# A hybrid convolution and sparse-attention layer with a Strassen-type feed-forward block

A Trainium2 kernel in Tile, and a series of changes to it. Each change is traced through the code, then its result is given.

The kernel runs one layer over 512 tokens of width 2048: modulated norms, convolution and attention branches, output projections, a squared-ReLU feed-forward block and a final norm. Products are mostly taken from high and low parts split by helpers such as `hilo`, `split` or `tsplit`, and the feed-forward block forms seven block products in place of eight. Its intermediate goes through the DRAM tiles `gd`; it is loaded back for `seven` and `four`, which accumulate the result in the eight `xt` tiles. Jobs queued in `waiting` apply the gate and the residual to parts of `xt` and add squares into columns of `ssum`, and `finish` scales and stores each row group. Python cycles name the buffers, and tracked accesses to each tile order the engines and the DMA queues.

## The inputs

The reference program's inputs, by name, type and shape:

~~~text
x: float32 [1, 512, 2048]
c: float32 [1, 2048]
w_ada: float32 [1, 2048, 12288]
b_ada: float32 [1, 12288]
norm1_g: float32 [1, 2048]
w_in: float32 [1, 2048, 5656]
conv_w: float32 [1, 3, 1024]
conv_b: float32 [1, 1024]
cmp_pe_k: float32 [1, 32, 128]
cmp_pe_v: float32 [1, 32, 128]
cmp_w1_k: float32 [1, 4096, 256]
cmp_w2_k: float32 [1, 256, 128]
cmp_w1_v: float32 [1, 4096, 256]
cmp_w2_v: float32 [1, 256, 128]
gnorm_conv_g: float32 [1, 1024]
gnorm_attn_g: float32 [1, 1024]
w_out: float32 [1, 2048, 2048]
norm2_g: float32 [1, 2048]
w_ff1: float32 [1, 2048, 8192]
w_ff2: float32 [1, 8192, 2048]
normf_g: float32 [2048]
~~~

## The kernel

This version passes the check below. Parts that the changes do not touch are left out, as marked.

~~~python
import math
from itertools import cycle
from contextlib import ExitStack
import concourse.bass as bass
import concourse.tile as tile
from concourse import mybir
from concourse._compat import with_exitstack
F32 = mybir.dt.float32
F32R = mybir.dt.float32r
BF16 = mybir.dt.bfloat16
AF = mybir.ActivationFunctionType
OP = mybir.AluOpType
AX = mybir.AxisListType
P = 128
T = 512
D = 2048
NK = D // P
HD = 128
NG = 2
NR = 4
NQ = T // P
NCMP = (T - 32) // 16 + 1
EPS = 1e-6
NEG = -1e30
SCALE = HD ** -0.5
BLOB = 1072
SLOT = 1024
NMAIN = 29
NSIDE = 7
NWA = 8
NBANK = 6
NLATE = 14
NATT = 3
NGATE = 6
NWARM = 3
SLACK = 4.0
MARGIN = 6.0
FAST = 378e3
V_BADA, V_N1, V_CW, V_CB, V_GC, V_GA, V_N2, V_C, V_ID, V_END = \
    0, 96, 112, 136, 144, 152, 160, 176, 192, 320
C_COS, C_SIN, C_MASK, C_CMASK, C_ROW, C_END = 0, 512, 1024, 1152, 1280, 1281
M_SH1, M_SC1, M_G1, M_SH2, M_SC2, M_G2 = range(6)
W_A, W_F, W_V, W_T = 64, 128, 134, 256
def weave(ap, m):
    names = " ".join("xyz"[:len(ap.shape) - 2])
    return ap.rearrange(f"p {names} (a b i) -> p {names} a i b", b=2, i=m)
def plainly(ap, m):
    names = " ".join("xyz"[:len(ap.shape) - 2])
    return ap.rearrange(f"p {names} (a i b) -> p {names} a i b", b=2, i=m)
def by_block(ap, pattern="p (r b i) -> p r i b"):
    return ap.rearrange(pattern, b=2, i=W_A)
class Order:
    RATE = 340e3
# ... lines 54 to 67 left out
        def __init__(self, order, name, real):
            self.order, self.name, self.real = order, name, real
        def __getattr__(self, op):
            def record(*args, **kw):
                self.order.record(self.name, op, getattr(self.real, op), args, kw)
            return record
    @staticmethod
    def extent(ap):
        pat = list(ap.ap)
        if ap.space == bass.MemoryType.DRAM:
            return ap.name, ap.offset, ap.offset + sum((n - 1) * abs(s) for s, n in pat)
        if ap.space == bass.MemoryType.PSUM:
            return ap.name, 0, T
        lo = ap.offset % pat[0][0] if pat[0][0] else ap.offset
        return ap.name, lo, lo + sum((n - 1) * abs(s) for s, n in pat[1:])
    @staticmethod
    def width(ap):
        n = 1
        for _, c in list(ap.ap)[1:]:
            n *= c
        return n
# ... lines 89 to 159 left out
    def keep(self, tile):
        self.kept.add(tile.name)
    def emit(self):
# ... lines 163 to 181 left out
        for _, i in sorted(best[1]):
            ins = self.tc.keep_in_program_order(nodes[i].call())
            if nodes[i].born:
                if prev is not None:
                    self.tc.add_manual_dep(
# ... lines 187 to 277 left out
def hybrid_layer(ctx: ExitStack, tc: tile.TileContext, a, out):
    nc = tc.nc
    PSUM = bass.MemoryType.PSUM
    consts = ctx.enter_context(tc.tile_pool(name="consts", bufs=1))
    small = ctx.enter_context(tc.tile_pool(name="small", bufs=4))
    mainp = ctx.enter_context(tc.tile_pool(name="mainp", bufs=NMAIN))
    dram = ctx.enter_context(tc.tile_pool(name="dram", bufs=1, space=bass.MemoryType.DRAM))
    front = ExitStack()
    attc = front.enter_context(tc.tile_pool(name="attc", bufs=1))
    stage = front.enter_context(tc.tile_pool(name="stage", bufs=2))
    def slot(dtype=F32, name="m"):
        return mainp.tile([P, SLOT], dtype, name=name, tag="m")
    def pair(dtype=F32, name="m"):
        return slot(dtype, name)[:, :2 * T].rearrange("p (a b) -> p a b", a=2)
# ... lines 292 to 295 left out
    ts = [small.tile([P, T], F32, name="t", tag="t", bufs=5) for _ in range(5)]
    scr, temps = ts[0].bitcast(BF16), cycle(ts[1:])
    accums = cycle([small.tile([P, T], F32, name="sacc", tag="acc2k", bufs=2) for _ in range(2)])
    wraw = cycle([stage.tile([P, BLOB + 16], F32, name="raw", bufs=3) for _ in range(3)])
    whl = cycle([[stage.tile([P, BLOB + 16], F32R, name=n) for n in ("wh", "wl")] for _ in range(2)])
    accs = cycle([small.tile([P, 2], F32, name="acc") for _ in range(4)])
    def temp(shape=(P, T), dtype=F32, name=None):
        t = next(temps)[:, :math.prod(shape[1:])].bitcast(dtype)
        if len(shape) == 4:
            return t.rearrange("p (a b c) -> p a b c", b=shape[2], c=shape[3])
        return t if len(shape) == 2 else t.rearrange("p (a b) -> p a b", b=shape[2])
    def accum(name=None):
        return next(accums)
    class lane:
        def __init__(self, n):
            self.n = n
        def __enter__(self):
            self.n, order.lane = order.lane, self.n
        def __exit__(self, *_):
            order.lane = self.n
    class floating:
        def __enter__(self):
            order.loose = True
        def __exit__(self, *_):
            order.loose = False
    def weights(src, cols=1024, spare=False):
        raw = next(wraw)[:, :cols]
        nc.sync.dma_start(out=raw, in_=src)
        wh, wl = (slot(F32R, name="sw") for _ in range(2)) if spare else next(whl)
        wh, wl = wh[:, :cols], wl[:, :cols]
        nc.scalar.activation(wh, raw, AF.Copy)
        nc.vector.tensor_tensor(out=wl, in0=raw, in1=wh.bitcast(F32), op=OP.subtract)
        return wh, wl
    def split(dst, src):
        nc.scalar.activation(dst[:, 0], src, AF.Copy)
        nc.vector.tensor_tensor(out=dst[:, 1], in0=src, in1=dst[:, 0].bitcast(F32), op=OP.subtract)
    def mm3_low(ps, lh, ll, rh, rl, start, stop):
        nc.tensor.matmul(ps, lh, rl, start=start, stop=False)
        nc.tensor.matmul(ps, lh, rh, start=False, stop=False)
        nc.tensor.matmul(ps, ll, rh, start=False, stop=stop)
    def mm3(ps, lh, ll, rh, rl, start, stop, more=False, m=0):
        if m:
            ps, rh, rl = plainly(ps, m), weave(rh, m), weave(rl, m)
        nc.tensor.matmul(ps, lh, rh, start=start, stop=False, skip_group_check=more)
        nc.tensor.matmul(ps, lh, rl, start=False, stop=False, skip_group_check=more)
        nc.tensor.matmul(ps, ll, rh, start=False, stop=stop, skip_group_check=more)
    vec = consts.tile([P, V_END], F32, name="vec")
# ... lines 343 to 350 left out
    attc_cst = attc.tile([P, 320], F32, name="cst")
# ... lines 352 to 357 left out
    ones = consts.tile([P, P], F32, name="ones")
    nc.vector.memset(ones, 1.0)
    eps = consts.tile([P, 1], F32, name="eps")
    nc.vector.memset(eps, EPS)
    mod = consts.tile([P, 96], F32, name="mod")
    aff = consts.tile([P, 2 * NK], F32, name="aff")
    cs = [pair(name="cs") for _ in range(2)]
    sc = small.tile([P, NK], F32, name="sc", bufs=1)
# ... lines 366 to 370 left out
    nc.scalar.activation(small.tile([P, 1], F32, name="junk", bufs=1), th[:, 0:1], AF.Sqrt, scale=0.0, bias=eps)
# ... lines 372 to 375 left out
    def dot(w, i, acc, n, c=None, t=None):
        nc.vector.tensor_tensor_reduce(out=scr if t is None else t, in0=w,
                                       in1=(cs if c is None else c)[i].rearrange("p a b -> p (a b)"), scale=1.0,
                                       scalar=acc[:, 0:1] if i else vec[:, V_BADA + n:V_BADA + n + 1],
                                       op0=OP.mult, op1=OP.add,
                                       accum_out=mod[:, n:n + 1] if i else acc[:, 0:1])
# ... lines 382 to 391 left out
    def col(which, k):
        return mod[:, which * NK + k:which * NK + k + 1]
    def row_norm(bank, square, width, dst, t0=0, t1=NQ):
        total = bank()
        for t in range(t0, t1):
            nc.tensor.matmul(total[:, t:t + 1], square[:, t * P:(t + 1) * P], ones[:, 0:1],
                             start=True, stop=True)
        return row_bcast(bank, total[:, t0:t1], width, dst[:, t0 * P:t1 * P])
    def row_bcast(bank, total, width, dst):
        n = total.shape[-1]
        rs = small.tile([P, NQ], F32, name="rs", bufs=3)[:, :n]
        nc.scalar.activation(rs, total, AF.Sqrt, scale=1.0 / width, bias=eps)
        nc.vector.reciprocal(rs, rs)
        ps = spread(bank, rs)
        if dst is not None:
            nc.scalar.activation(dst, ps[:, :n * P], AF.Copy)
        return ps
    def spread(bank, v):
        ps = bank()
        for n in range(v.shape[-1]):
            nc.tensor.matmul(ps[:, n * P:(n + 1) * P], v[:, n:n + 1].to_broadcast([P, P]), ident,
                             start=True, stop=True)
        return ps
    def modulate(x, k, which, sh):
        t = temp(name="tmod")[:, :x.shape[-1]]
        nc.scalar.activation(t, x, AF.Identity, scale=aff[:, which * NK + k:which * NK + k + 1],
                                 bias=col(sh, k))
        return t
    def scale_col(which, k, sc, g):
        nc.vector.scalar_tensor_tensor(out=aff[:, which * NK + k:which * NK + k + 1], in0=col(sc, k),
                                           scalar=1.0, in1=vec[:, g + k:g + k + 1], op0=OP.add, op1=OP.mult)
    proj = ExitStack()
    side = proj.enter_context(tc.tile_pool(name="side", bufs=NSIDE, reuse_waits="tile"))
    psp = proj.enter_context(tc.tile_pool(name="psp", bufs=8, space=PSUM))
    banks = cycle([psp.tile([P, T], F32, name="ps") for _ in range(8)])
    def bank():
        return next(banks)
# ... lines 429 to 431 left out
    def busy(x):
        nc.tensor.matmul(idle[:, :x.shape[-1]], ident, x, start=True, stop=True)
# ... lines 434 to 458 left out
    csd = [dram.tile([P, 2, T], F32, name=f"csd{i}") for i in range(2)]
# ... lines 460 to 465 left out
    def tokens(k, r):
        x = xs[k // 2][:, k % 2]
        if k < 3:
            nc.vector.scalar_tensor_tensor(out=x, in0=r, scalar=aff[:, k:k + 1], in1=x, op0=OP.mult, op1=OP.mult)
            h = side.tile([P, 2, T], F32R, name="h")
# ... lines 471 to 473 left out
        h = side.tile([P, 2, T], F32R, name="h") if k < NSIDE else pair(F32R, name="h_m")
# ... lines 475 to 477 left out
    def low(h, t, sh=None):
        if sh is None:
            nc.vector.tensor_tensor(out=h[:, 1], in0=t, in1=h[:, 0].bitcast(F32), op=OP.subtract)
        else:
            nc.vector.scalar_tensor_tensor(out=h[:, 1], in0=t, scalar=sh, in1=h[:, 0].bitcast(F32), op0=OP.add,
                                               op1=OP.subtract)
        hs.append(h)
    def rope(dst, ps, turned=False):
# ... lines 486 to 497 left out
        yield 0.65
    def rope_split(dst, ps, scale):
        t = temp(name="rs2")
        yield from rope(t, ps, True)
        nc.scalar.activation(dst[:, 0], t, AF.Copy, scale=scale)
        yield 0.0
        nc.vector.scalar_tensor_tensor(out=dst[:, 1], in0=t, scalar=scale, in1=dst[:, 0].bitcast(F32),
                                           op0=OP.mult, op1=OP.subtract)
        yield 0.65
    kc, kwin = [], []
    kslc = [attc.tile([P, 2, 32 + T], F32R, name=f"kslc{g}") for g in range(NG)]
# ... lines 509 to 540 left out
    def blob(s):
        return weights(a[steps[s][0]][steps[s][1]])
# ... lines 543 to 549 left out
    nc.scalar.activation(small.tile([P, 1], F32, name="junk", bufs=1), eps, AF.Tanh)
# ... lines 551 to 618 left out
    def other():
        return next(others)
# ... lines 621 to 646 left out
    def tick():
        if background:
            try:
                with lane(-1):
                    next(background[0])
            except StopIteration:
                background.pop(0)
    def project(src, tiles):
        ps = bank()
        for half in range(2):
# ... lines 657 to 664 left out
    vcmp = attc.tile([P, NG, 2, P], F32R, name="vcmp")
# ... lines 666 to 668 left out
    attc.tile([P, 56], F32, name="fill")
# ... lines 670 to 775 left out
    gates = attc.tile([P, NQ, NG, NR, 3], F32, name="gates")
    vv, vps = {}, []
    def gate(g, t):
        return gates[:, t, g].rearrange("p r b -> p (r b)")
    def open_gate(g, t):
        nc.vector.tensor_scalar(gate(g, t), gate(g, t), 1.0, 0.5, op0=OP.add, op1=OP.mult)
    def hold(g, t, src):
        if t % 2 == 0:
            vps.append(pair(F32R, name="vv").rearrange("p h (t c) -> p h t c", t=2))
        vv[g, t] = vps[-1][:, :, t % 2]
        split(vv[g, t], src[:, :256])
    def values(g):
        pv = [both[i] for i in (4, 6, 7, 5)] if g else [bank() for _ in range(NQ)]
        for n, blk in enumerate(range(4) if g == 0 else (2, 3, 1, 0)):
# ... lines 790 to 799 left out
            if g == 0 and blk == 1:
                with floating():
                    row_norm(other, sacc, 1024, rc)
                    nc.scalar.activation(small.tile([P, 1], F32, name="junk", bufs=1), rc[:, 0:1], AF.Tanh)
# ... lines 804 to 815 left out
    def head(n):
        q = pair(F32R, name="q")
        for _ in rope_split(q, raws[n], SCALE):
            pass
        qs.append(q)
    def mixed(j):
        y = ys[j // 2][:, j % 2]
        nc.vector.scalar_tensor_tensor(out=y, in0=y, scalar=vec[:, V_GC + j:V_GC + j + 1], in1=rc,
                                       op0=OP.mult, op1=OP.mult)
        m = pair(F32R, name="mix")
        split(m, y)
        mix.append(m)
    def heads(g):
        for n in range(g * NR, g * NR + NR):
            head(n)
            yield
    def between():
        yield from heads(0)
        for j in range(8):
            mixed(j)
            if j % 2:
                yield
# ... lines 838 to 871 left out
    pa = att.enter_context(tc.tile_pool(name="pa", bufs=8, reuse_waits="tile"))
    pss = att.enter_context(tc.tile_pool(name="pss", bufs=3, space=PSUM, reuse_waits="tile"))
    psw = att.enter_context(tc.tile_pool(name="psw", bufs=2, space=PSUM, reuse_waits="tile"))
    psv = att.enter_context(tc.tile_pool(name="psv", bufs=1, space=PSUM, reuse_waits="tile"))
    pst = att.enter_context(tc.tile_pool(name="pst", bufs=2, space=PSUM, reuse_waits="tile"))
    ssq = attc.tile([P, NG, NQ], F32, name="ssq")
# ... lines 878 to 884 left out
    pws = cycle([psw.tile([P, T], F32, name="pw") for _ in range(2)])
    scores = cycle([pss.tile([P, T], F32, name="s") for _ in range(3)])
    turned = cycle([pst.tile([P, T], F32, name="pt") for _ in range(2)])
    pvs = cycle([psv.tile([P, T], F32, name="pv")])
    ps_ = cycle([pa.tile([P, T], F32, name="p") for _ in range(8)])
    tts = cycle([pa.tile([P, 2, T], F32R, name="tt", bufs=3) for _ in range(3)])
    pcs = cycle([attc.tile([P, NR + 3, 32], F32, name="pc", bufs=2) for _ in range(2)])
    srs = cycle([attc.tile([P, P], F32, name="sr")])
    cols4 = {n: cycle([small.tile([P, NR], F32, name=n) for _ in range(4)]) for n in ("nm", "sm", "cf")}
# ... lines 894 to 909 left out
    def attention(g, qb):
        L = (qb + 1) * P
# ... lines 912 to 1018 left out
    tot = small.tile([P, NQ], F32, name="tot", bufs=1)
# ... lines 1020 to 1043 left out
    ffp = ffn.enter_context(tc.tile_pool(name="ffp", bufs=2, reuse_waits="tile"))
    psf = ffn.enter_context(tc.tile_pool(name="psf", bufs=8, space=PSUM, reuse_waits="tile"))
    HT = T // 2
    rw = cycle([ffp.tile([P, 1024], F32, name="rw", bufs=6) for _ in range(6)])
    ffp.tile([P, 48], F32, name="skip", bufs=1)
    gt = cycle([ffp.tile([P, 2, 2, HT], F32R, name="gt", bufs=3) for _ in range(3)])
    raw12 = cycle([ffp.tile([P, 1024], F32, name="gt", bufs=3) for _ in range(3)])
    gb = cycle([ffp.tile([P, 2, HT], F32R, name="gb", bufs=1)])
    p1s = cycle([ffp.tile([P, HT], F32, name="p1", bufs=3) for _ in range(3)])
    sg = {t: cycle([ffp.tile([P, 1024], d, name="sg", bufs=2) for _ in range(2)])
          for t, d in (("first", F32R), ("sums", F32))}
    hl = cycle([ffp.tile([P, n], F32R, name=f"hl{n}", bufs=b) for n, b in ((2176, 2), (2128, 1))
                for _ in range(b)])
    banks = cycle([psf.tile([P, T], F32, name="pf") for _ in range(8)])
    LO, HI = slice(0, HT), slice(HT, T)
    halves = (LO, HI)
    whole = slice(0, T)
    def bankf():
        return next(banks)
    def raw_blob(src):
        raw = next(rw)
        nc.sync.dma_start(out=raw, in_=src)
        return raw
    def hl_tile(lo=0):
        t = next(hl)
        return t[:, lo:lo + 1024], t[:, lo + 1024:lo + 2048]
    def hl_split():
        t = next(hl)
        return [bass.AP(tensor=t.tensor, offset=t.offset + o, ap=[t.ap[0], [528, 2], [1, 512]]) for o in (0, 1088)]
    def columns(w, k):
        return w[:, k * P:(k + 1) * P] if len(w.shape) == 2 else w[:, k // 4, k % 4 * P:(k % 4 + 1) * P]
    def hilo(dst, src, minus=False):
        if len(dst[0].shape) == 3:
            src = src.rearrange("p (a b) -> p a b", a=2)
        if minus:
            nc.scalar.activation(dst[0], src, AF.Copy, scale=-1.0)
            nc.vector.scalar_tensor_tensor(out=dst[1], in0=src, scalar=-1.0, in1=dst[0].bitcast(F32),
                                           op0=OP.mult, op1=OP.subtract)
        else:
            nc.scalar.activation(dst[0], src, AF.Copy)
            nc.vector.tensor_tensor(out=dst[1], in0=src, in1=dst[0].bitcast(F32), op=OP.subtract)
        return dst
    def square_into(sacc, xm, c, first):
        def like(v):
            return v if len(xm.shape) == 2 else v.rearrange("p (c t) -> p c t", c=2)
        if first:
            nc.scalar.activation(like(sacc[:, c]), xm, AF.Square)
        else:
            sq = temp(name="sq")[:, c]
            nc.scalar.activation(like(sq), xm, AF.Square)
            nc.vector.tensor_tensor(out=sacc[:, c], in0=sacc[:, c], in1=sq, op=OP.add)
    def residual(ps, m, c):
        xm = x1[m // 4 * 2 + m % 2][:, :, m // 2 % 2]
        if c == whole:
            ps = ps.rearrange("p (c t) -> p c t", c=2)
        else:
            xm = xm[:, int(c != LO)]
        nc.vector.scalar_tensor_tensor(out=xm, in0=ps, scalar=col(M_G1, m), in1=xm,
                                       op0=OP.mult, op1=OP.add)
        square_into(sacc, xm, c, m == 0)
    late_ada(len(behind), 4, nc.sync)
    x1d = [dram.tile([P, 2, 2, HT], F32, name=f"x1d{i}") for i in range(NK // 2)]
    sacc = accum()
    pm = [bankf() for _ in range(8)]
    for k in range(8):
        wh, wl = oa[k] if k < 2 else hilo(hl_tile(16), raw_blob(a["w_oa"][k]))
        for i in range(8):
            s = slice(i * P, (i + 1) * P)
            mm3(pm[i], wh[:, s], wl[:, s], mixa[k][:, 0], mixa[k][:, 1], k == 0, k == 7, m=W_F)
    for i in range(8):
        residual(pm[i][:, whole], i, whole)
        if i % 4 > 1:
            j = i // 4 * 2 + i % 2
            nc.gpsimd.dma_start(out=x1d[j], in_=x1[j])
    kept = []
    for i in range(8):
        if i < 3:
            dst = hl_tile() if i else hl_split()
        elif i == 3:
            dst = [next(sg["first"]) for _ in range(2)]
        elif i == 4:
            dst = [next(gt).rearrange("p a b c -> p (a b c)")
                   for _ in range(2)]
        else:
            dst = [slot(F32R, name="kw")[:, :1024] for _ in range(2)]
        kept.append(hilo(dst, raw_blob(a["w_oa2"][i])))
    def late_out(hf):
        ps = []
# ... lines 1132 to 1134 left out
            wh, wl = kept[i]
            for k in range(8):
                mm3(ps[-1][:, halves[i % 2]], columns(wh, k), columns(wl, k), mixa[k][:, 0, halves[hf]],
                    mixa[k][:, 1, halves[hf]], k == 0, k == 7, m=W_F)
        for i in range(8):
            c = halves[hf]
            residual(ps[i // 2][:, halves[i % 2]], 8 + i, c)
            if i % 4 > 1:
                j = 4 + i // 4 * 2 + i % 2
                nc.gpsimd.dma_start(out=x1d[j][:, hf], in_=x1[j][:, hf])
    B1, U6, T5, B2, T7, B3, T4, G12 = range(8)
    r2 = accum("rc")
    tok = [[None] * 4 for _ in range(7)]
    def tslot():
        return slot(F32R, name="tk")[:, :4 * HT].rearrange("p (k h t) -> p k h t", k=2, h=2)
    def tsplit(dst, src):
        nc.scalar.activation(dst[:, :, 0], src, AF.Copy)
        nc.vector.tensor_tensor(out=dst[:, :, 1], in0=src, in1=dst[:, :, 0].bitcast(F32), op=OP.subtract)
    def sub(dst, x, y, op=OP.subtract):
        nc.vector.tensor_tensor(out=dst, in0=x, in1=y, op=op)
    def normed(i, hf):
        c = halves[hf]
        x = x1[i][:, hf]
        t = temp((P, 2, HT), name="xr")
        nc.vector.tensor_tensor(out=t, in0=x, in1=r2[:, None, c].to_broadcast([P, 2, HT]), op=OP.mult)
        for j in range(2):
            k = i // 2 * 4 + i % 2 + 2 * j
            nc.scalar.activation(x[:, j], t[:, j], AF.Identity, scale=aff[:, NK + k:NK + k + 1],
                                 bias=col(M_SH2, k))
    def half_norm(hf, dst):
        with floating():
            row_norm(bankf, sacc, D, dst, 2 * hf, 2 * hf + 2)
    def low_tokens():
        for i in range(8):
            normed(i, 0)
            b = (B1, B2)[i % 2]
            tok[b][i // 2] = tslot()
            tsplit(tok[b][i // 2], x1[i][:, 0])
    def high_tokens():
        for q in range(4):
            tok[T5][q], tok[B3][q] = tslot(), tslot()
            t5 = temp((P, 2, HT), name="t5")
            for u in range(2):
                normed(2 * q + u, 1)
            sub(t5, x1[2 * q][:, 1], x1[2 * q][:, 0])
            tsplit(tok[B3][q], x1[2 * q + 1][:, 1])
            tsplit(tok[T5][q], t5)
        for q in range(4):
            t7, u6, t4 = [temp((P, 2, HT), name="t") for _ in range(3)]
            x, y = x1[2 * q], x1[2 * q + 1]
            sub(t7, x[:, 1], y[:, 1])
            sub(u6, x[:, 0], t7)
            sub(t4, y[:, 0], u6)
            for i, t in ((T7, t7), (U6, u6), (T4, t4)):
                tok[i][q] = tslot()
                tsplit(tok[i][q], t)
    def plus(dst, x, src):
        if src is None:
            sub(dst, dst, x, OP.add)
        else:
            nc.gpsimd.dma_start(out=dst, in_=src, accum_op=OP.add)
    def operands(raw, minus=False, reset=False, have=None, add=None):
        a11, a21, a22, a12 = raw
        s1, s2 = [next(sg["sums"]) for _ in range(2)]
        sub(s1, a21, a22, OP.add)
        sub(s2, s1, a11, OP.add)
        yield hilo(hl_split() if reset else hl_tile(), a11)
        yield hilo(hl_tile(), s2)
        yield hilo(hl_tile(), s1, minus)
        yield hilo(hl_tile(), a12)
        plus(a21, a11, add and add[0])
        yield hilo(hl_tile(), a21)
        plus(s2, a12, add and add[1])
        yield hilo(hl_tile(), s2)
        yield have if have else hilo(hl_tile(), a22)
    def run(ps, w, toks, first, last, base=0, n=8, c=LO):
        wh, wl = w
        for k in range(n):
            t = toks[k // 2][:, k % 2]
            mm3(ps[:, c], columns(wh, base + k), columns(wl, base + k), t[:, 0], t[:, 1], first and k == 0, last and k == n - 1, True, W_F)
    CHAIN = {B1: ("a", True, False), U6: ("b", True, False), T5: ("c", True, False),
             B2: ("a", False, True), T7: ("b", False, False), B3: ("c", False, True),
             T4: ("b", False, True)}
    gd = [[[dram.tile([P, 2, 2, HT], F32R, name=f"g{f}_{i}_{j}") for j in range(2)] for i in range(8)]
          for f in range(8)]
    def outcome(p, x, y, zv):
        store = nc.sync if p >= 30 else nc.gpsimd
        if p >= 28:
            for src, idx in ((x, (B1, B2)), (y, (B3, G12))):
                g = next(gt)
                tsplit(g, src)
                for j in range(2):
                    store.dma_start(out=gd[7][idx[j]][p % 4 // 2][:, p % 2].bitcast(F32), in_=g[:, j].bitcast(F32))
            return
        z, v = zv
        sub(z[:, 0], x[:, 0], y[:, 1])
        sub(z[:, 1], y[:, 1], y[:, 0])
        sub(v[:, 0], z[:, 0], y[:, 0], OP.add)
        sub(v[:, 1], x[:, 1], v[:, 0])
        for src, idx in ((x, (B1, B2)), (z, (T5, T7)), (v, (U6, T4))):
            g = next(gt)
            tsplit(g, src)
            for j in range(2):
                store.dma_start(out=gd[p // 4][idx[j]][p % 4 // 2][:, p % 2].bitcast(F32), in_=g[:, j].bitcast(F32))
        g = next(gb)
        split(g, y[:, 0])
        store.dma_start(out=gd[p // 4][B3][p % 4 // 2][:, p % 2].bitcast(F32), in_=g.bitcast(F32))
    def ff1(p):
        raw = [raw_blob(a["w_f1"][p, b]) for b in range(4)]
        ps = {}
        x, y = temp((P, 2, HT), name="gx"), temp((P, 2, HT), name="gy")
        for i, w in enumerate(operands(raw, True, p % 4 == 3, add=[a["w_f1"][p, b] for b in (0, 3)] if p < 29 else None)):
            ch, first, last = CHAIN[i]
            if first:
                ps[ch] = bankf()
            run(ps[ch], w, tok[i], first, True)
            b = ps[ch][:, :HT]
            if i == B1:
                p1 = next(p1s)
                nc.scalar.activation(p1, b, AF.Copy)
            elif i == U6:
                sub(y[:, 1], p1, b)
            elif i == T5:
                sub(y[:, 0], b, p1, OP.add)
            elif i == B2:
                nc.scalar.activation(x[:, 0], b, AF.Relu)
            elif i == T7:
                sub(y[:, 0], b, y[:, 0])
            elif i == B3:
                sub(y[:, 1], b, y[:, 1], OP.add)
                nc.scalar.activation(y, y, AF.Relu)
                nc.scalar.activation(y, y, AF.Square)
            elif i == T4:
                sub(x[:, 1], b, p1)
                nc.scalar.activation(x[:, 1], x[:, 1], AF.Relu)
        nc.scalar.activation(x, x, AF.Square)
        outcome(p, x, y, [temp((P, 2, HT), name="gz") for _ in range(2)])
    A11, A21, A22, A12 = range(4)
    NP = 2
    plan = [(p, b, i, u, 0, i == B1) for p in range(NP)
            for b, i, u in ((A11, B1, 0), (A21, B1, 1), (A12, B2, 0), (A22, B2, 1))]
    for p, blobs in ((1, (A21, A12, A22, A11)), (0, (A21, A22, A11, A12))):
        for n, b in enumerate(blobs):
            u = int(b in (A21, A22))
            plan.append((p, b, T5 if b in (A11, A21) else B3, u, 1,
                         all((c in (A21, A22)) != u for c in blobs[:n])))
    makes = {0: (5,), 2: (6,), 4: (7,), 8: (11,), 9: (14,), 10: (15,)}
    stay = {8: 5, 9: 6, 10: 7, 12: 1, 13: 3}
    made, results, firsts = {}, {}, {}
    spare = slot(name="snap")[:, :1024]
    gsums = [spare[:, j * HT:(j + 1) * HT] for j in (2, 3)]
    def make(n):
        p, b = plan[n][:2]
        if n == 1:
            dst = [next(sg["first"]) for _ in range(2)]
        elif n == 3:
            dst = [next(gt).rearrange("p a b c -> p (a b c)")
                   for _ in range(2)]
        else:
            dst = hl_tile() if n % 4 else hl_split()
        made[n] = hilo(dst, raw_blob(a["w_f1"][p, b]))
    def results_of(p):
        x, y, z, v = [temp((P, 2, HT)) for _ in range(4)]
        for u in range(2):
            nc.scalar.activation(x[:, u], results[p, u][:, LO], AF.Relu)
            sub(y[:, 1 - u], firsts[p, u], results[p, u][:, HI], OP.add)
        nc.scalar.activation(x, x, AF.Square)
        nc.scalar.activation(y, y, AF.Relu)
        nc.scalar.activation(y, y, AF.Square)
        outcome(p, x, y, (z, v))
    def gate_part(s):
        gsum, b = gsums[s // 8 % 2], s % 8
        order.margin = MARGIN
        nc.sync.dma_start(out=spare[:, :T], in_=a["w_gate"][s])
        order.margin = 0.0
        for j in range(2):
            w, c = spare[:, j * HT:(j + 1) * HT], sc[:, 2 * b + j:2 * b + j + 1]
            if b + j == 0:
                nc.vector.tensor_scalar(gsum, w, c, None, op0=OP.mult)
            else:
                nc.vector.scalar_tensor_tensor(out=gsum, in0=w, scalar=c, in1=gsum, op0=OP.mult, op1=OP.add)
    def gate_sum(n):
        total, gsum = bankf(), gsums[n % 2]
        m = M_G2 * NK + NK - NGATE + 2 * n
        for i in range(2):
            nc.tensor.matmul(total[:, i:i + 1], gsum[:, i * P:(i + 1) * P], ones[:, 0:1], start=True, stop=True)
        nc.vector.tensor_tensor(out=mod[:, m:m + 2], in0=total[:, :2], in1=vec[:, V_BADA + m:V_BADA + m + 2],
                                op=OP.add)
    def part(n):
        p, b, i, u, hf, first = plan[n]
        if hf == 0 and first:
            results[p, u] = bankf()
        run(results[p, u], made[stay.get(n, n)], tok[i], first, True, c=halves[hf])
        if i == B1:
            firsts[p, u] = spare[:, (2 * p + u) * HT:(2 * p + u + 1) * HT] if p < 2 \
                else next(p1s)
            nc.scalar.activation(firsts[p, u], results[p, u][:, LO], AF.Copy)
        for m in makes.get(n, ()):
            make(m)
# ... lines 1334 to 1349 left out
    for p in range(NP, 32):
# ... lines 1351 to 1353 left out
        for s in [s for s in range(4 * NGATE) if when[s] == p]:
            gate_part(s)
    xt = []
    base = [spare[:, j * T:(j + 1) * T] for j in range(2)]
    gdr = dram.tile([NK, P], F32, name="gdr")
    def part_of(h, t, U, u):
        return xt[4 * U + 2 * h + t][:, u * T:(u + 1) * T]
    def turned(ps, w, toks, t, c, first, last):
        for k in range(2):
            s = slice(k * T, (k + 1) * T)
            x = toks[c][:, k].rearrange("p h (i b) -> p h b i", b=2)[:, :, t]
            mm3(ps, x[:, 0], x[:, 1], w[0][:, s], w[1][:, s], first and k == 0, last and k == 1, True, W_T)
    def blocks(n):
        src = a["w_f2"][n]
        a11, a21, a22, s = [], [], [], []
        for c in range(2):
            for tiles, b in ((a21, 1), (a22, 2), (a11, 0)):
                tiles.append(raw_blob(src[b, c]))
            s.append(next(sg["sums"]))
            sub(s[c], a21[c], a22[c], OP.add)
        yield [hilo(hl_tile(), s[c]) for c in range(2)]
        for c in range(2):
            sub(s[c], s[c], a11[c], OP.add)
            plus(a21[c], None, src[0, c])
        yield [hilo(hl_tile(), s[c]) for c in range(2)]
        for c in range(2):
            plus(s[c], None, src[3, c])
        a12 = [next(raw12) for _ in range(2)]
        for c in range(2):
            nc.sync.dma_start(out=a12[c], in_=src[3, c])
        for x in (a11, a21, a12, a22, s):
            yield [hilo(hl_tile(), x[c]) for c in range(2)]
    CHAIN = ((T5, "c", True), (U6, "b", True), (B1, "a", True), (T7, "b", False), (B2, "a", False),
             (T4, "b", False), (B3, "c", False))
    GOES = {U6: (1, 0, True, True), T5: (1, 1, True, True), B2: (0, 0, False, True), T7: (1, 1, False, False),
            B3: (1, 0, False, False), T4: (0, 1, False, True)}
    def seven(f, U):
        ps = {}
        for (i, ch, first), ws in zip(CHAIN, blocks(2 * f + U)):
            if first:
                ps[ch] = [bankf() for _ in range(2)]
            for c, w in enumerate(ws):
                for t in range(2):
                    turned(ps[ch][t], w, tok[i], t, c, first and c == 0, c == 1)
            for t in range(2):
                b = ps[ch][t]
                if i == B1:
                    x = base[2 * U + t]
                    if f == 0:
                        nc.scalar.activation(x, b, AF.Copy)
                    else:
                        sub(x, b, x, OP.add)
                    continue
                h, u, neg, new = GOES[i]
                x = part_of(h, t, U, u)
                if new and f == 0:
                    nc.scalar.activation(x, b, AF.Copy, scale=-1.0 if neg else 1.0)
                else:
                    sub(x, x, b, OP.subtract if neg else OP.add)
    def add_base(U):
        for t in range(2):
            b = base[2 * U + t]
            for h, u, neg in ((1, 0, False), (1, 1, True), (0, 1, True)):
                x = part_of(h, t, U, u)
                sub(x, x, b, OP.subtract if neg else OP.add)
    def residual_of(h, t, U, u, xr):
        ps = next(turns)
        for i in range(4):
            nc.tensor.transpose(ps[:, i * P:(i + 1) * P], xr[i % 2][:, h, i // 2, t * P:(t + 1) * P], ident)
        return ps
    def gated(x, h, t, U, u, xr):
        sub(x, x, gate[U][:, u * T:(u + 1) * T], OP.mult)
        sub(x, x, residual_of(h, t, U, u, xr), OP.add)
    def squares(x, h, t, n):
        nc.scalar.activation(temp(name="sq")[:, :x.shape[-1]], x, AF.Square, accum_out=ssum[2 * h + t][:, n:n + 1])
    pieces = [(h, t) for h in range(2) for t in range(2)]
    def residuals(U, u):
        xr = [slot(name="xr")[:, :1024].rearrange("p (c j t) -> p c j t", c=2, j=2) for _ in range(2)]
        for j in range(2):
            nc.sync.dma_start(out=xr[j], in_=x1d[4 * U + 2 * u + j])
        return xr
    def gate_later(U, u, last=False):
        xr = residuals(U, u)
        for h, t in pieces:
            def job(h=h, t=t):
                x = part_of(h, t, U, u)
                gated(x, h, t, U, u, xr)
                if not last:
                    squares(x, h, t, 2 * U + u)
            waiting.append(job)
    def some(n):
        for _ in range(min(n, len(waiting))):
            waiting.pop(0)()
    def four(U, u):
        src = a["w_f2"][14 + U]
        jobs = [(k, b, c) for k, b in enumerate((1, 2) if u else (0, 3)) for c in range(2)]
        if (U, u) != (1, 1):
            ps = [next(outs) for _ in pieces]
            for k, b, c in jobs:
                w = hilo(hl_tile(), raw_blob(src[b, c]))
                for n, (h, t) in enumerate(pieces):
                    turned(ps[n], w, quads[h][k], t, c, k == c == 0, k == c == 1)
                some(1)
            for n, (h, t) in enumerate(pieces):
                x = part_of(h, t, U, u)
                sub(x, x, ps[n], OP.add)
            gate_later(U, u)
            return
        held = [hl_tile() for _ in range(3)] + [[slot(F32R, name="hw")[:, :1024] for _ in range(2)]]
        ws = [hilo(dst, raw_blob(src[b, c])) for dst, (_, b, c) in zip(held, jobs)]
        for h, t in pieces:
            ps = next(outs)
            for w, (k, b, c) in zip(ws, jobs):
                turned(ps, w, quads[h][k], t, c, k == c == 0, k == c == 1)
            some(2)
            step = HT if (h, t) == pieces[-1] else T
            for n in range(T // step):
                c = slice(n * step, (n + 1) * step)
                x, y = part_of(h, t, U, u)[:, c], temp(name="gb")[:, :step]
                sub(y, ps[:, c], gate[U][:, u * T:(u + 1) * T][:, c], OP.mult)
                sub(x, x, y, OP.add)
                squares(x, h, t, 3 + n)
            finish(h, t, 3 + T // step)
    def finish(h, t, n):
        i = 2 * h + t
        rs = small.tile([P, NQ], F32, name="rs", bufs=3)[:, :1]
        nc.vector.tensor_reduce(out=rs, in_=ssum[i][:, :n], axis=AX.X, op=OP.add)
        nc.scalar.activation(rs, rs, AF.Sqrt, scale=1.0 / D, bias=eps)
        nc.vector.reciprocal(rs, rs)
        for U in range(2):
            x = xt[4 * U + i]
            if n > 4 and U == 0:
                sub(x, x, normg[0], OP.mult)
                nc.scalar.activation(x, x, AF.Copy, scale=rs[:, 0:1])
            else:
                nc.vector.scalar_tensor_tensor(out=x, in0=x, scalar=rs[:, 0:1], in1=normg[U], op0=OP.mult, op1=OP.mult)
            nc.sync.dma_start(out=out[i][:, U * 1024:(U + 1) * 1024], in_=x)
    for f in range(7):
        for i, _, _ in CHAIN:
            for j in range(2):
                tok[i][j] = tslot()
                nc.sync.dma_start(out=tok[i][j].bitcast(F32), in_=gd[f][i][j].bitcast(F32))
        for U in range(2):
            if f == 0:
                xt += [slot(name="xt")[:, :1024] for _ in range(4)]
                if U:
                    base += [next(temps) for _ in range(2)]
                    temps = cycle([next(temps) for _ in range(3)])
            seven(f, U)
        if f == 1:
            nc.sync.dma_start(out=gdr.rearrange("k p -> p k"), in_=mod[:, M_G2 * NK:])
    quads = [[None] * 2 for _ in range(2)]
    for i, (h, k) in ((B1, (0, 0)), (B2, (0, 1)), (G12, (1, 0)), (B3, (1, 1))):
        quads[h][k] = [tslot() for _ in range(2)]
        for j in range(2):
            nc.sync.dma_start(out=quads[h][k][j].bitcast(F32), in_=gd[7][i][j].bitcast(F32))
    def over_tokens(src, name):
        tiles = []
        for U in range(2):
            tiles.append(slot(name=name)[:, :1024])
            nc.sync.dma_start(out=tiles[-1], in_=bass.AP(tensor=src.tensor, offset=src.offset + U * 1024, ap=[[0, P], [1, 1024]]))
        return tiles
    gate = over_tokens(gdr, "gate")
    normg = over_tokens(a["normf"], "normg")
    ssum = [small.tile([P, 8], F32, name="ssum", bufs=4) for _ in range(4)]
    last8 = [bankf() for _ in range(8)]
    outs, turns = cycle(last8[:6]), cycle(last8[6:])
    waiting = []
    for U in (1, 0):
        add_base(U)
# ... lines 1524 to 1529 left out
def _stored(np, m):
    return np.arange(2 * m).reshape(m, 2).T.reshape(-1)
def _in_turn(np, m):
    return np.arange(2 * m).reshape(2, m).T.reshape(-1)
# ... lines 1534 to 1550 left out
def _layouts(np, x, c, w_ada, b_ada, norm1_g, w_in, conv_w, conv_b, cmp_pe_k, cmp_pe_v, cmp_w1_k,
             cmp_w2_k, cmp_w1_v, cmp_w2_v, gnorm_conv_g, gnorm_attn_g, w_out, norm2_g, w_ff1, w_ff2,
             normf_g):
    def tiles(w):
        k, n = w.shape
        h = k // 1024
        return w.reshape(h, 8, P, n // P, P).transpose(3, 0, 2, 1, 4).reshape(h * n // P, P, 1024)
    def cols(v):
        return v.reshape(-1, P).T
    def quads(w):
        w = w.reshape(-1, 2, 2, P, 1024)
        return np.stack([w[:, 0, 0], w[:, 1, 0], w[:, 1, 1], w[:, 0, 1]], axis=1)
    w_in = w_in[0]
    d = {"cst": _shape_constants(np)}
    xt = x[0].T.reshape(NK // 2, 2, P, T).transpose(0, 2, 1, 3)
    d["xt"] = xt.reshape(NK // 2, P, 2, T // P, P)[..., _stored(np, W_A)].reshape(xt.shape)
    d["xr"] = xt.reshape(NK // 2, P, 2, 2, T // 2)[..., _in_turn(np, W_F)].reshape(xt.shape)
    early = D * 6 - P * NGATE
    d["w_ada"] = w_ada[0][:, :early].T.reshape(-1, P, 2, 1024).transpose(0, 2, 1, 3).reshape(-1, P, 1024)
# ... lines 1570 to 1576 left out
    d["w_cv"] = conv[:, :1024].reshape(NK, P, 1024)
    d["w_conv"] = tiles(conv[:, 1024:])
    d["w_q"] = w_in[:, 3072:4096].reshape(8, 2, P, 2, 512).transpose(3, 0, 2, 1, 4).reshape(16, P, 1024)
    wv = [np.concatenate([w_in[:, 4864 + P * g:4864 + P * g + P], w_in[:, 5376 + P * g:5376 + P * g + P],
# ... lines 1581 to 1583 left out
    d["cmp_w1"] = np.concatenate([w[0][..., _stored(np, W_F)].reshape(8, 4, P, 256).transpose(0, 2, 1, 3).reshape(8, P, 1024)
                                  for w in (cmp_w1_k, cmp_w1_v)])
    d["w_oc"] = tiles(w_out[0][:1024])
    d["w_oa"] = w_out[0][1024:, :1024].reshape(8, P, 1024)
    d["w_oa2"] = tiles(w_out[0][1024:, 1024:])
    d["w_f1"] = quads(w_ff1[0].reshape(8, 2, P, 32, 2, P).transpose(3, 4, 1, 2, 0, 5))
    f2 = w_ff2[0].reshape(8, 2, 2, 2, P, 2, 2, T)[..., _stored(np, W_T)].transpose(0, 5, 6, 3, 1, 4, 2, 7)
# ... lines 1591 to 1594 left out
OUT_SHAPE = (NQ, P, D)
def unpack(out):
    import numpy as np
    once = _in_turn(np, W_F)
    full = np.empty((2, T // 2, D), out.dtype)
    full[:, once] = out.reshape(2, T // 2, D)
    return full.reshape(1, T, D)
def kernel(**inputs):
# ... lines 1603 to 1608 left out
    args = {k[3:]: nc.dram_tensor(k, v.shape, mybir.dt.from_np(v.dtype), kind="ExternalInput").ap()
            for k, v in arrays.items()}
    out = nc.dram_tensor("out", OUT_SHAPE, F32, kind="ExternalOutput").ap()
# ... lines 1612 to 1616 left out
~~~

## The check

Each version is built for the chip and then run in the instruction-level simulator with its race detector on. The run must end, and the outputs must be finite and agree with the reference within bounds. A version can fail by a data race (a PSUM bank conflict among them), a semaphore race, a deadlock, NaN or inf, wrong values, a read of memory that it has not written, or a refusal by the build. The simulator fills memory that was never written with NaN and refuses most reads of bytes that still belong to an earlier tile. Tile gives a tile its slot at its first write; tiles of one tag take their slots in the order in which the code first writes them, while other ready work may be reordered; a deadlock over slots is found when the kernel is built.

## Change 1, to the kernel above

This one passes the check and is taken as given; some later changes start from it.

~~~diff
--- before.py
+++ after.py
@@ -1366,11 +1366,14 @@
     def blocks(n):
         src = a["w_f2"][n]
         a11, a21, a22, s = [], [], [], []
+        first = n < 2
         for c in range(2):
-            for tiles, b in ((a21, 1), (a22, 2), (a11, 0)):
+            for tiles, b in ((a21, 1), (a22, 2)):
                 tiles.append(raw_blob(src[b, c]))
             s.append(next(sg["sums"]))
             sub(s[c], a21[c], a22[c], OP.add)
+        for c in range(2):
+            a11.append(raw_blob(src[0, c]))
         yield [hilo(hl_tile(), s[c]) for c in range(2)]
         for c in range(2):
             sub(s[c], s[c], a11[c], OP.add)
@@ -1440,6 +1443,8 @@
                 gated(x, h, t, U, u, xr)
                 if not last:
                     squares(x, h, t, 2 * U + u)
+                if (U, u) == (0, 1):
+                    sub(xt[2 * h + t], xt[2 * h + t], normg[0], OP.mult)
             waiting.append(job)
     def some(n):
         for _ in range(min(n, len(waiting))):
@@ -1480,14 +1485,14 @@
         nc.vector.tensor_reduce(out=rs, in_=ssum[i][:, :n], axis=AX.X, op=OP.add)
         nc.scalar.activation(rs, rs, AF.Sqrt, scale=1.0 / D, bias=eps)
         nc.vector.reciprocal(rs, rs)
-        for U in range(2):
-            x = xt[4 * U + i]
-            if n > 4 and U == 0:
-                sub(x, x, normg[0], OP.mult)
-                nc.scalar.activation(x, x, AF.Copy, scale=rs[:, 0:1])
-            else:
-                nc.vector.scalar_tensor_tensor(out=x, in0=x, scalar=rs[:, 0:1], in1=normg[U], op0=OP.mult, op1=OP.mult)
-            nc.sync.dma_start(out=out[i][:, U * 1024:(U + 1) * 1024], in_=x)
+        x = xt[4 + i]
+        for c in (slice(T, 2 * T), slice(0, T)) if i == 3 else (slice(0, 2 * T),):
+            nc.vector.scalar_tensor_tensor(out=x[:, c], in0=x[:, c], scalar=rs[:, 0:1], in1=normg[1][:, c], op0=OP.mult,
+                                           op1=OP.mult)
+            nc.sync.dma_start(out=out[i][:, 1024 + c.start:1024 + c.stop], in_=x[:, c])
+        x = xt[i]
+        nc.scalar.activation(x, x, AF.Copy, scale=rs[:, 0:1])
+        (nc.scalar if i == 3 else nc.gpsimd).dma_start(out=out[i][:, :1024], in_=x)
     for f in range(7):
         for i, _, _ in CHAIN:
             for j in range(2):
~~~

## Change 2, on top of change 1

~~~diff
--- before.py
+++ after.py
@@ -1366,14 +1366,11 @@
     def blocks(n):
         src = a["w_f2"][n]
         a11, a21, a22, s = [], [], [], []
-        first = n < 2
         for c in range(2):
-            for tiles, b in ((a21, 1), (a22, 2)):
+            for tiles, b in ((a21, 1), (a22, 2), (a11, 0)):
                 tiles.append(raw_blob(src[b, c]))
             s.append(next(sg["sums"]))
             sub(s[c], a21[c], a22[c], OP.add)
-        for c in range(2):
-            a11.append(raw_blob(src[0, c]))
         yield [hilo(hl_tile(), s[c]) for c in range(2)]
         for c in range(2):
             sub(s[c], s[c], a11[c], OP.add)
@@ -1486,13 +1483,15 @@
         nc.scalar.activation(rs, rs, AF.Sqrt, scale=1.0 / D, bias=eps)
         nc.vector.reciprocal(rs, rs)
         x = xt[4 + i]
-        for c in (slice(T, 2 * T), slice(0, T)) if i == 3 else (slice(0, 2 * T),):
-            nc.vector.scalar_tensor_tensor(out=x[:, c], in0=x[:, c], scalar=rs[:, 0:1], in1=normg[1][:, c], op0=OP.mult,
-                                           op1=OP.mult)
-            nc.sync.dma_start(out=out[i][:, 1024 + c.start:1024 + c.stop], in_=x[:, c])
+        for u in (1, 0):
+            y, g = x[:, u * T:(u + 1) * T], normg[1][:, u * T:(u + 1) * T]
+            nc.vector.scalar_tensor_tensor(out=y, in0=y, scalar=rs[:, 0:1], in1=g, op0=OP.mult, op1=OP.mult)
+            if i == 3 or u == 0:
+                y = y if i == 3 else x
+                nc.sync.dma_start(out=out[i][:, 1024 + (u if i == 3 else 0) * T:2048 if u or i < 3 else 1024 + T], in_=y)
         x = xt[i]
         nc.scalar.activation(x, x, AF.Copy, scale=rs[:, 0:1])
-        (nc.scalar if i == 3 else nc.gpsimd).dma_start(out=out[i][:, :1024], in_=x)
+        nc.scalar.dma_start(out=out[i][:, :1024], in_=x)
     for f in range(7):
         for i, _, _ in CHAIN:
             for j in range(2):
~~~

This change restores the interleaved `a11` loads, scales the second output half in two column pieces in `finish`, and issues every first-half store from the scalar queue. Two things are to be checked: whether the computed slices store columns 1024 to 2048 of each `out[i]` completely, from columns already scaled, and whether the `rw` rotation keeps every `a11`, `a21` and `a22` block until its last reader.

The loop in `finish` takes `u` 1 and then `u` 0, so with `T` 512 it scales columns 512 to 1023 of `xt[4 + i]` and then 0 to 511. For `i` 0 to 2 nothing is stored at `u` 1; at `u` 0, `y` becomes `x` and the target is 1024 to 2048, after both halves are scaled. For `i` 3, `u` 1 stores to 1536 through 2048 and `u` 0 to 1024 through 1536, each from the half just scaled. The range is covered without a gap, and the read-after-write edge on the tile orders each store.

`blocks` draws six `rw` tiles a call: `a21`, `a22`, `a11` for `c` 0, then for `c` 1. `rw` cycles over six, so the draws of one call name six different tiles. Their readers are the sums, the addition of `a11`, the DMA accumulating into `a21` and the `hilo` calls, all inside the seven yields that the seven entries of `CHAIN` consume. The next call reloads a tile behind these readers and waits for them. The removed `first` had no use in `blocks` of the version it starts from.

Verdict: it passes the check.

Result: the version passed the check.

## Change 3, on top of change 2

~~~diff
--- before.py
+++ after.py
@@ -1461,13 +1461,15 @@
                 sub(x, x, ps[n], OP.add)
             gate_later(U, u)
             return
+        for i in range(4):
+            waiting.append(lambda x=xt[i]: sub(x, x, normg[0], OP.mult))
         held = [hl_tile() for _ in range(3)] + [[slot(F32R, name="hw")[:, :1024] for _ in range(2)]]
         ws = [hilo(dst, raw_blob(src[b, c])) for dst, (_, b, c) in zip(held, jobs)]
         for h, t in pieces:
             ps = next(outs)
             for w, (k, b, c) in zip(ws, jobs):
                 turned(ps, w, quads[h][k], t, c, k == c == 0, k == c == 1)
-            some(2)
+            some(len(waiting) if h == t == 1 else 3)
             step = HT if (h, t) == pieces[-1] else T
             for n in range(T // step):
                 c = slice(n * step, (n + 1) * step)
~~~

This change appends four jobs multiplying `xt[0]` to `xt[3]` by `normg[0]` in the last `four` call and drains `waiting` three at a time, emptying it at the last piece. Two things are to be checked: whether each of these tiles is multiplied by `normg[0]` exactly once in total, and whether every job on a tile has run before `finish` scales and stores that tile.

The version it starts from already holds `sub(xt[2 * h + t], xt[2 * h + t], normg[0], OP.mult)` in each job of `(0, 1)`, and the diff leaves that line. The four appended lambdas do the same product on `xt[0]` to `xt[3]` again. At the piece with `h == t == 1`, `some(len(waiting) ...)` empties the list before `finish(h, t, 3 + T // step)`. By then the `(0, 1)` job on `xt[3]` and the lambda on `xt[3]` have both run. That tile carries `normg[0]` squared when `activation` scales it by `rs` and the store sends it out.

On the order against `finish`, the drain covers `xt[3]` completely. For the first three pieces the line pops at most three jobs, and `pop(0)` serves the older jobs before the lambdas; that line does not tie a lambda to the `finish` of its own tile.

The fault at `xt[3]` needs none of that: two products come before its store where the norm has one, so columns 0 to 1023 of `out[3]` are wrong.

Verdict: it gives wrong values.

Result: the version gave wrong values.

~~~text
output 0 (1, 512, 2048): relative error 1.424e+01 (under 2e-2 is asked for); farthest at (0, 331, 994): -6014.17041015625 for -247.9528045654297
~~~

## Change 4, on top of change 2

~~~diff
--- before.py
+++ after.py
@@ -1449,13 +1449,13 @@
     def four(U, u):
         src = a["w_f2"][14 + U]
         jobs = [(k, b, c) for k, b in enumerate((1, 2) if u else (0, 3)) for c in range(2)]
-        if (U, u) != (1, 1):
+        if u == 0:
             ps = [next(outs) for _ in pieces]
             for k, b, c in jobs:
                 w = hilo(hl_tile(), raw_blob(src[b, c]))
                 for n, (h, t) in enumerate(pieces):
                     turned(ps[n], w, quads[h][k], t, c, k == c == 0, k == c == 1)
-                some(1)
+                some(2)
             for n, (h, t) in enumerate(pieces):
                 x = part_of(h, t, U, u)
                 sub(x, x, ps[n], OP.add)
~~~

This change sends `four(0, 1)` down the path formerly kept for `(1, 1)` and pops two `waiting` jobs per weight block in the other path. Two things are to be checked: whether the `(0, 1)` columns of `xt[0]` to `xt[3]` still get their residual and `normg[0]` without that `gate_later` call, and whether `finish` runs once per `(h, t)`, after all of `ssum` is complete.

The residual of the `(0, 1)` columns comes from `gated`, and their `normg[0]` product from the line beside it, both in the job that `gate_later(U, u)` queues. `four` makes that call under the condition that now reads `u == 0`. `four(0, 1)` instead adds `ps` times the gate straight into `x`, so these columns lose the gating of the earlier sum, the residual and the gain. That alone would spoil values, but it would show only when the outputs are compared.

`finish` is met earlier. It now runs from both calls with `u` 1, twice for each `(h, t)`. On the first piece `step` is 512, so `squares` writes column 3 and `finish(0, 0, 4)` reduces `ssum[0][:, :4]`. Columns 0 and 2 belong to the jobs of `(0, 0)` and `(1, 0)`. Column 1 is `2 * U + u` for `(0, 1)`, and its `squares` stood in the job that is no longer queued.

The `tensor_reduce` therefore reads a column of `ssum[0]` that was never written.

Verdict: it reads memory that it has not written, or goes out of bounds.

Result: the version read memory that it had not written, or went out of bounds.

~~~text
RuntimeError: Attempt to read data for sbuf tensor ssum_5865 (id: 429) accessed memory that's partially uninitialized
~~~

## Change 5, on top of change 2

~~~diff
--- before.py
+++ after.py
@@ -1440,8 +1440,6 @@
                 gated(x, h, t, U, u, xr)
                 if not last:
                     squares(x, h, t, 2 * U + u)
-                if (U, u) == (0, 1):
-                    sub(xt[2 * h + t], xt[2 * h + t], normg[0], OP.mult)
             waiting.append(job)
     def some(n):
         for _ in range(min(n, len(waiting))):
~~~

This change removes the multiplication of `xt[2 * h + t]` by `normg[0]` from the `gate_later` jobs of `(0, 1)`. Two things are to be checked: whether `normg[0]` is applied exactly once to `xt[0]` to `xt[3]` before `finish` stores `out[i][:, :1024]`, and whether the `(0, 1)` jobs still finish `gated` and `squares` on each tile before `finish` reads it.

In the version it starts from, `finish` treats two tiles for each `i`. `xt[4 + i]` goes through `scalar_tensor_tensor` with `rs` and a slice of `normg[1]`. `xt[i]` goes through `nc.scalar.activation(x, x, AF.Copy, scale=rs[:, 0:1])`, which multiplies by `rs` only. The gain of that half was supplied by `sub(xt[2 * h + t], xt[2 * h + t], normg[0], OP.mult)`, the line the diff removes. The count of multiplications by `normg[0]` goes from one to zero.

The job of `(0, 1)` still calls `gated` and then `squares` on its columns, and the removed line stood after both. Column 1 of `ssum` is filled as in the version it starts from, so `rs` is the right norm and the order against `finish` is intact.

`normg[0]` is loaded by `over_tokens` from `a["normf"]`, a gain for each of the first 1024 columns and an input of the kernel. `out[i][:, :1024]` is stored as the normalised row without that gain, for all four values of `i`, so these columns are wrong.

Verdict: it gives wrong values.

Result: the version gave wrong values.

~~~text
output 0 (1, 512, 2048): relative error 6.843e-01 (under 2e-2 is asked for); farthest at (0, 331, 994): -10.222558975219727 for -247.9528045654297
~~~

## Change 6, on top of change 1

~~~diff
--- before.py
+++ after.py
@@ -1377,13 +1377,13 @@
         yield [hilo(hl_tile(), s[c]) for c in range(2)]
         for c in range(2):
             sub(s[c], s[c], a11[c], OP.add)
-            plus(a21[c], None, src[0, c])
+            plus(a21[c], a11[c], None if first else src[0, c])
         yield [hilo(hl_tile(), s[c]) for c in range(2)]
-        for c in range(2):
-            plus(s[c], None, src[3, c])
-        a12 = [next(raw12) for _ in range(2)]
+        a12 = [slot(name="a12")[:, :1024] if first else next(raw12) for _ in range(2)]
         for c in range(2):
             nc.sync.dma_start(out=a12[c], in_=src[3, c])
+        for c in range(2):
+            plus(s[c], a12[c], None if first else src[3, c])
         for x in (a11, a21, a12, a22, s):
             yield [hilo(hl_tile(), x[c]) for c in range(2)]
     CHAIN = ((T5, "c", True), (U6, "b", True), (B1, "a", True), (T7, "b", False), (B2, "a", False),
~~~

This change loads `a12` before the last sum and, for the first two `blocks` calls, holds it in `mainp` slots and adds `a11` and `a12` on the vector engine instead of by accumulating DMA. Two things are to be checked: whether `mainp` can give `a12` its slots at first write without a circular wait, and whether `a21[c]` and `s[c]` receive the same addends on both paths.

`mainp` has `NMAIN`, 29, slots under one tag. During the first feed-forward product, seven rows of `tok` with four tiles each and `spare` take all 29, so nothing else is live there. In the `f` loop the live tiles are `spare`, 14 new `tok` tiles, at most eight `xt` and one `a12` pair: 25. The slots they need are given up by the old `tok` tiles, whose last readers are earlier matmuls that do not depend on `a12`. The pair of `n` 0 ends with its `hilo`, and even with the pair of `n` 1 beside it 27 slots would be taken. Every wait points to earlier work, so no circle forms.

`plus` with `src` `None` does `sub(dst, dst, x, OP.add)`; otherwise a DMA adds `src`. `a11[c]` was loaded from `src[0, c]` and `a12[c]` from `src[3, c]`, so both paths add the same block. The six `rw` draws of a call name six tiles, so `a11[c]` still holds its block. The load of `a12` now precedes `plus`, and the vector addition waits for it through the tile.

Verdict: it passes the check.

Result: the version passed the check.

## Change 7, on top of change 1

~~~diff
--- before.py
+++ after.py
@@ -1366,14 +1366,11 @@
     def blocks(n):
         src = a["w_f2"][n]
         a11, a21, a22, s = [], [], [], []
-        first = n < 2
         for c in range(2):
-            for tiles, b in ((a21, 1), (a22, 2)):
+            for tiles, b in ((a21, 1), (a22, 2), (a11, 0)):
                 tiles.append(raw_blob(src[b, c]))
             s.append(next(sg["sums"]))
             sub(s[c], a21[c], a22[c], OP.add)
-        for c in range(2):
-            a11.append(raw_blob(src[0, c]))
         yield [hilo(hl_tile(), s[c]) for c in range(2)]
         for c in range(2):
             sub(s[c], s[c], a11[c], OP.add)
@@ -1492,7 +1489,7 @@
             nc.sync.dma_start(out=out[i][:, 1024 + c.start:1024 + c.stop], in_=x[:, c])
         x = xt[i]
         nc.scalar.activation(x, x, AF.Copy, scale=rs[:, 0:1])
-        (nc.scalar if i == 3 else nc.gpsimd).dma_start(out=out[i][:, :1024], in_=x)
+        nc.scalar.dma_start(out=out[i][:, :1024], in_=x)
     for f in range(7):
         for i, _, _ in CHAIN:
             for j in range(2):
~~~

This change interleaves the `a11` loads with `a21` and `a22` again in `blocks` and issues every first-half output store from the scalar queue. Two things are to be checked: whether each `rw` tile keeps its `a21`, `a22` or `a11` block until its last reader under the new rotation order, and whether each store of `out[i][:, :1024]` waits for the `activation` that scales `xt[i]`.

`rw` cycles over six tiles, and one `blocks` call draws six: `a21`, `a22`, `a11` for `c` 0, then for `c` 1. No tile is drawn twice in a call. The first sum reads `a21` and `a22`, the next adds `a11`, a DMA accumulates into `a21`, and `hilo` reads all three. These all lie within the generator's seven yields, and `zip` with the seven entries of `CHAIN` takes every one. A tile is reloaded only by a later draw, whose DMA waits for these accesses. The removed `first` was not used in `blocks` of the version it starts from.

`nc.scalar.activation(x, x, AF.Copy, scale=rs[:, 0:1])` writes `xt[i]`, and the next line's DMA reads it. Sharing the scalar queue would not suffice alone. The Trainium skill's "DMA: Bandwidth & Descriptors" says that the wait of a DMA is made on the issuing sequencer before dispatch. The read-after-write edge on `xt[i]` places that wait, for each of the four stores. They cover columns 0 to 1023, apart from the sync stores from 1024 on.

Verdict: it passes the check.

Result: the version passed the check.
